# A change to a kernel

A Trainium2 kernel in raw Bass. Each change is traced through the code before it is run; then its result is given, and at the end why.

## The inputs

From the reference program:

~~~python
D_MODEL = 1024
BATCH = 1
SEQ = 1024
DEPTH = 1
PLE_DIM = 256
EPS = 1e-6
GLA_HEADS = 4
GLA_DK = 64
GLA_DV = 128
GLA_RANK = 16
GLA_TAU = 16.0
GLA_CHUNK = 64
GLA_WIDTH = GLA_HEADS * GLA_DV
NSA_HEADS = 8
NSA_KV_HEADS = 2
NSA_GROUP = NSA_HEADS // NSA_KV_HEADS
NSA_DH = 64
NSA_WIDTH = NSA_HEADS * NSA_DH
NSA_KVW = NSA_KV_HEADS * NSA_DH
CMP_LEN = 32
CMP_STRIDE = 16
CMP_HIDDEN = 2 * NSA_DH
SLC_BLOCK = 64
SLC_TOPN = 16
WINDOW = 512
Q_BLOCK = 128
N_BRANCH = 3
ROPE_THETA = 500000.0
ROPE_DIM = NSA_DH // 4
MIX_WIDTH = GLA_WIDTH + NSA_WIDTH
SPLIT_SIZES = [
    GLA_HEADS * GLA_DK,
    GLA_HEADS * GLA_DK,
    GLA_WIDTH,
    GLA_RANK,
    GLA_WIDTH,
    NSA_WIDTH,
    NSA_KVW, NSA_KVW,
    NSA_KVW, NSA_KVW,
    NSA_KVW, NSA_KVW,
    NSA_HEADS * N_BRANCH,
    NSA_WIDTH,
]
IN_WIDTH = int(sum(SPLIT_SIZES))
SPLIT_POINTS = [int(v) for v in np.cumsum(SPLIT_SIZES)[:-1]]
kernel_name = "hymba_gla_nsa_sandwich_ple"
_drawn_inputs = setup_inputs
def setup_inputs(seed: int = 0) -> dict:
    key = jax.random.key(seed)
    ks = jax.random.split(key, 24)
    f32 = jnp.float32
    def nrm(k, shape, scale):
        return jax.random.normal(k, shape, f32) * scale
    def gain(k, shape):
        return 1.0 + 0.01 * jax.random.normal(k, shape, f32)
    L = DEPTH
    return {
        "x": nrm(ks[0], (BATCH, SEQ, D_MODEL), 1.0),
        "p": nrm(ks[1], (DEPTH, BATCH, SEQ, PLE_DIM), 1.0),
        "pre_norm": gain(ks[2], (L, D_MODEL)),
        "w_in": nrm(ks[3], (L, D_MODEL, IN_WIDTH), D_MODEL ** -0.5),
        "gla_a_up": nrm(ks[4], (L, GLA_RANK, GLA_HEADS * GLA_DK), GLA_RANK ** -0.5),
        "gla_a_bias": nrm(ks[5], (L, GLA_HEADS * GLA_DK), 0.1),
        "gla_out_norm": gain(ks[6], (L, GLA_DV)),
        "cmp_pos_k": nrm(ks[7], (L, CMP_LEN, NSA_DH), 0.02),
        "cmp_w1_k": nrm(ks[8], (L, CMP_LEN * NSA_DH, CMP_HIDDEN), (CMP_LEN * NSA_DH) ** -0.5),
        "cmp_w2_k": nrm(ks[9], (L, CMP_HIDDEN, NSA_DH), CMP_HIDDEN ** -0.5),
        "cmp_pos_v": nrm(ks[10], (L, CMP_LEN, NSA_DH), 0.02),
        "cmp_w1_v": nrm(ks[11], (L, CMP_LEN * NSA_DH, CMP_HIDDEN), (CMP_LEN * NSA_DH) ** -0.5),
        "cmp_w2_v": nrm(ks[12], (L, CMP_HIDDEN, NSA_DH), CMP_HIDDEN ** -0.5),
        "w_out": nrm(ks[13], (L, MIX_WIDTH, D_MODEL), MIX_WIDTH ** -0.5),
        "post_norm": gain(ks[14], (L, D_MODEL)),
        "ple_proj": nrm(ks[15], (L, PLE_DIM, D_MODEL), PLE_DIM ** -0.5),
        "ple_gate": nrm(ks[16], (L, D_MODEL, D_MODEL), D_MODEL ** -0.5),
        "ple_norm": gain(ks[17], (L, D_MODEL)),
    }
def setup_inputs(seed=0):
    import zlib
    import numpy as np
    out = dict(_drawn_inputs(seed))
    spreads = {}
    factors = {'pre_norm': 4.432,
     'gla_out_norm': 46.924,
     'cmp_pos_k': 90.107,
     'cmp_pos_v': 157.159,
     'post_norm': 124.55,
     'ple_norm': 200.0,
     'gla_a_bias': 2.776}
    for name, (base, spread) in spreads.items():
        noise = np.random.default_rng([zlib.crc32(name.encode()), seed]).standard_normal(out[name].shape)
        drawn = base * np.exp(spread * noise) if base else spread * noise
        out[name] = __import__('jax').numpy.asarray(drawn.astype(out[name].dtype))
    for name, factor in factors.items():
        out[name] = (out[name] * factor).astype(out[name].dtype)
    return out
~~~

## The kernel

This version passes the check below. Parts that the changes do not touch are left out, as marked.

~~~python
from contextlib import ExitStack
import numpy as np
import concourse.bass as bass
from concourse import mybir
F32 = mybir.dt.float32
F32R = mybir.dt.float32r
BF16 = mybir.dt.bfloat16
U16 = mybir.dt.uint16
U32 = mybir.dt.uint32
ALU = mybir.AluOpType
ACT = mybir.ActivationFunctionType
FREE = mybir.AxisListType.X
P = 128
# ... lines 14 to 20 left out
CLEN, CSTR = 32, 16
# ... lines 22 to 39 left out
def shape_constants():
# ... lines 41 to 47 left out
    end = np.arange(P, dtype=np.float32) * CSTR + CLEN - 1
    angc = (end[:, None] * inv.astype(np.float32)).astype(np.float32)
# ... lines 50 to 66 left out
    for n, z in enumerate(LEVELS):
# ... lines 68 to 76 left out
def build_program(nc, a):
    chunks = chunk_plan()
    cidx = {c[0]: i for i, c in enumerate(chunks)}
# ... lines 80 to 167 left out
    XB = [sb(f"gla_x{i}", [P, 2, SEQ], F32, at) for i, at in enumerate((R7, R7 + 8192, R6))]
# ... lines 169 to 209 left out
    PSUM = ctx.enter_context(nc.psum_tensor("psum", [P, 8, 512], F32))
# ... lines 211 to 291 left out
    s_qtr = sem("qk_turned")
    s_qhi = sem("qk_hi")
    s_qlo = sem("qk_lo")
    s_qk = sem("scores")
# ... lines 296 to 345 left out
    def reader(c, b):
        name = chunks[c][0]
        if name in plain:
            return "A" if b % 2 == 0 else "D"
        return "A" if name in ("pgA", "pgB") else "D"
    order = [(c, b) for c in range(len(chunks)) for b in range(chunks[c][3])]
    read_count = {}
    n_read = {"A": 0, "D": 0}
# ... lines 354 to 357 left out
    def wait_read(eng, c, b):
        eng.wait_ge(s_eva if reader(c, b) == "A" else s_evd, read_count[c, b])
    def wait_chunk_read(eng, c):
        last = {reader(c, b): b for b in range(chunks[c][3])}
        for b in last.values():
            wait_read(eng, c, b)
# ... lines 364 to 370 left out
    for c, k in piece:
        used_count.append((used_count[-1] if used_count else 0) + (c > 0 and k < final_piece(c)))
    def wait_used(eng, i):
        c, k = piece[i]
        if k < final_piece(c):
            eng.wait_ge(s_wused, used_count[i])
        elif k == chunks[c][2] - 1:
            eng.wait_ge(s_bank, bank0[c + 1])
        else:
            eng.wait_ge(s_bank, bank0[c] + 4)
    def normed(t):
        return TMP[:, t]
    def w_hi(i):
        if i < KD:
            return AGH[:, i]
        late = i - (len(piece) - 2)
        return Wh[:, i % SPLIT] if late < 0 else WX[:, late, 0]
    def w_lo(i):
        if i < KD:
            return AGL[:, i]
        late = i - (len(piece) - 2)
        return Wl[:, i % SPLIT] if late < 0 else WX[:, late, 1]
    def w_in(i):
        return AGR[:, i] if i < KD else raw[:, i % RAW]
    def wait_loaded(eng, i):
        if i < KD:
            eng.wait_ge(s_ag[[lo <= i < hi for lo, hi in LOADS].index(True)], 48)
        else:
            eng.wait_ge(s_raw[i % RAW], 16 * ((i - KD) // RAW + 1))
    def turned_parts(u):
        lo, hi = GROUPS[min(u // 4, 2)]
        ks = [2 * (u % 4), 2 * (u % 4) + 1] if u < KD else [u - KD]
        return [(k, lo, hi, bank(3 + u % 5)[:, n * 256:n * 256 + (hi - lo) * P]) for n, k in enumerate(ks)]
    def halves(ap, z, first):
        v = ap.rearrange("p c (n z) -> p (c n) z", z=z)
        return v[:, :, 0:z // 2] if first else v[:, :, z // 2:z]
    def level_bank(lev, half, par):
        return 4 * (lev % 3 == 1 or lev == 6) + 2 * half + par
    qorder = ((3, 2, 1, 0, 4, 5, 6, 7), (7, 0, 6, 1, 5, 2, 4, 3))
    EARLY = 4
    TRING, ORING = 2, 2
    steps = [(kv, qt, br) for kv in range(NKV) for qt in qorder[kv] for br in range(3)]
    def head_column(g):
        return (g % 2 * 2 + g // 2) * P
    def span(qt, br):
        if br == 0:
            return 0, NCMP
        n = qt + 1 if br == 1 else min(qt + 1, WT)
        return (qt + 1 - n) * P, n * P
    units = []
    first_unit = []
    for s, (kv, qt, br) in enumerate(steps):
        first_unit.append(len(units))
        units += [(s, i) for i in range(-(-span(qt, br)[1] // P))]
    first_unit.append(len(units))
    scaler = ("P", "APAP", "VPAP")
    events, event_of = [], {}
    for s_, (kv_, qt_, br_) in enumerate(steps):
        for g_ in range(GRP if br_ else 1):
            event_of[s_, g_] = len(events)
            events.append((s_, g_))
    def masked_count(s, g):
        return sum(1 for t, h in events[:event_of[s, g] + 1] if steps[t][2])
    def turned_width(s):
        return GRP * P if steps[s][2] else 2 * P
    def compressed_count(s):
        return s // 3 + 1
    def bank_pair(s, g):
        return event_of[s, g] % 2 * 2
    def pair_freed(s, g):
        return events[event_of[s, g] - 2] if event_of[s, g] >= 2 else None
    def scores_at(s, g):
        nk = span(*steps[s][1:])[1]
        first = 128 if nk == 640 else 0
        b = bank_pair(s, g)
        return PSUM[:, b:b + 2].rearrange("p a b -> p (a b)")[:, first:first + nk], 512 - first
    def scaled_count(e, s):
        return sum(scaler[br].count(e) for _, _, br in steps[:s + 1])
    stacks = [("q", h, 0) for h in range(4)] + [("c", 0, 0)] + [("k", h, 0) for h in (0, 2, 1, 3)] \
        + [("q", 0, 1), ("k", 0, 1), ("q", 1, 1), ("k", 2, 1), ("q", 2, 1), ("k", 1, 1), ("q", 3, 1), ("k", 3, 1)]
    first_half, soon = 9, 13
    stack_bank = [4, 5, 0, 2, 4, 5, 4, 5, 4] + [5, 4, 5, 4] + [1, 3, 1, 3]
# ... lines 453 to 458 stand in the diff
        late = EARLY <= s // 3 < EARLY + 2 and s % 3 == 1
        return first_unit[s - 5 + late]
# ... lines 461 to 467 stand in the diff
        ops, after = {}, {}
        for k in range(KD):
            if k >= 2:
                ops["gate_hi", k] = "A", 630, 5
                after["gate_hi", k] = [("gate_mm", k - 3)]
                ops["gate_lo", k] = "G", 1310, 0
                after["gate_lo", k] = [("gate_hi", k)]
            if k < WHOLE:
                ops["gate_mm", k] = "P", 2880, 5
                after["gate_mm", k] = [("gate_lo", k)]
        for b in range(4):
            ops["gate_end", b] = "P", 680 * (KD - WHOLE) + 160, 5
            after["gate_end", b] = [("gate_lo", KD - 1)]
            ops["gate_z", b] = "V", 690, 0
            after["gate_z", b] = [("gate_end", b)]
            ops["first_mul", b] = "V", 680, 100
            after["first_mul", b] = []
            ops["gate_mul", b] = "V", 680, 0
            after["gate_mul", b] = [("gate_sig", 0), ("gate_z", 3)]
        ops["gate_sig", 0] = "A", 5320, 0
        after["gate_sig", 0] = [("gate_z", 2), ("first_mul", 3)]
        for u, (kind, _, half) in enumerate(stacks):
            before = [v for v in range(u) if stack_bank[v] == stack_bank[u]]
            late = 16 if u >= soon else 0
            ops["stack_turn", u] = "P", {"q": 600, "k": 1100, "c": 450}[kind], late
            after["stack_turn", u] = [("stack_lo", v) for v in before[-1:]]
            if u in stack_piece:
                after["stack_turn", u] += [("gate_mm", stack_piece[u])]
            elif half:
                after["stack_turn", u] += [("gate_end", 3), ("gate_z", gate_bank["nzB"].index(stack_bank[u]))]
            ops["stack_hi", u] = "A", {"q": 1200, "k": 600, "c": 280}[kind], late
            after["stack_hi", u] = [("stack_turn", u)]
            ops["stack_lo", u] = "V", {"q": 1390, "k": 690, "c": 290}[kind], late
            after["stack_lo", u] = [("stack_hi", u)]
        for s, step in enumerate(steps):
            nk = span(*step[1:])[1]
            freed = pair_freed(s, 0)
            after_pair = lambda f: [] if f is None else [("mask_max", GRP * f[0] + f[1]) if steps[f[0]][2] else ("csum", f[0])]
            reuse = ("turn", buffer_free(s) - 1)
            if step[2] == 0:
                ops["cscore", s] = "P", 600, s
                after["cscore", s] = after_pair(freed) + [("stack_lo", stacks_needed(step) - 1)]
                for kind, eng, dur, *deps in (("csum", "V", 680, ("cscore", s), reuse), ("cmask", "G", 670, ("csum", s)),
                                              ("cmax", "V", 400, ("cmask", s)), ("csub", "G", 610, ("cmax", s)),
                                              ("cexp", "A", 410, ("csub", s)), ("gate", "V", 620, ("cexp", s)),
                                              ("gates", "G", 200, ("gate", s)), ("cscale", "G", 610, ("gates", s))):
                    ops[kind, s] = eng, dur, s
                    after[kind, s] = deps + [("gate_mul", 3)] * (s == 3 * EARLY)
                continue
            for g in range(GRP):
                n = GRP * s + g
                ops["score", n] = "P", 0.86 * nk + 290, s
                after["score", n] = after_pair(pair_freed(s, g)) + [("stack_lo", stacks_needed(step) - 1)]
                ops["mask_max", n] = "V", 1.04 * nk + 158, s
                after["mask_max", n] = [("score", n), reuse]
                ops["exponent", n] = "A", 0.845 * nk + 375, s
                after["exponent", n] = [("mask_max", n)]
                e = scaler[step[2]][g]
                ops["scale" + e, n] = e if e != "P" else "G", {"V": 0.7, "A": 0.84, "P": 2.5}[e] * nk + {"V": 210, "A": 285, "P": 285}[e], s
                after["scale" + e, n] = [("gates", s)]
            ops["gate", s] = "V", 173, s
            after["gate", s] = [("exponent", GRP * s + GRP - 1)]
            ops["gates", s] = "G", 200, s
            after["gates", s] = [("gate", s)]
        for u, (s, i) in enumerate(units):
            j = s // 3
            few = steps[s][2] == 0
            ops["turn", u] = "P", 380 if few else 600, s
            after["turn", u] = ([("scale" + scaler[steps[s][2]][g], GRP * s + g) for g in range(GRP)]
                                if steps[s][2] else [("cscale", s)]) + [("low", u - TRING), ("stack_lo", soon - 1)]
            ops["high", u] = "A", 384 if few else 597, s
            after["high", u] = [("turn", u), ("values", u - 4)] + [("gate_lo", KD - 1) if u < 3 else ("gate_end", 3)] * (u < 4)
            ops["low", u] = "V", 418 if few else 686, s
            after["low", u] = [("high", u)] + [("gate_end", 3)] * (u < 4)
            ops["values", u] = "P", 690, s
            after["values", u] = [("low", u), ("output", j - ORING), ("gate_z", j if j < ORING else 3)]
        for j in range(2 * NT):
            ops["half", j] = "A", 600, 3 * j + 2
            after["half", j] = [("values", first_unit[3 * j + 3] - 1), ("output", j - 1)]
            ops["output", j] = "V", 1300, 3 * j + 2
            after["output", j] = [("half", j), ("gate_mul", 3)]
        kinds = ["values", "half", "output", "low", "high", "turn", "gate", "gates", "cmax", "cexp", "csub", "cmask", "cscale", "scaleV", "scaleA", "scaleP",
                 "exponent", "csum", "mask_max", "cscore", "score", "gate_z", "gate_mul", "first_mul", "gate_sig", "stack_lo", "stack_hi", "stack_turn",
# ... lines 551 to 561 stand in the diff
                e = ops[op][0]
                rest[op] = ops[op][1] + max([remaining(u) + hand.get(e + ops[u][0], 0) for u in users[op]], default=0)
# ... lines 564 to 590 stand in the diff
    def probs(s):
        kv, qt, br = steps[s]
        if br == 2 and s // 3 < EARLY:
            return PSL[:, (s // 3) % 2, :, 512:1024]
        return (PCM, PSL, PWN)[br][:, (s // 3) % 2]
    block = ctx.enter_context(nc.Block())
    @block.sync
    def _(sp):
        sp.dma_start(CT[:], a["consts"]).then_inc(s_const, 16)
        sp.dma_start(gpre[:], a["pre_norm"][0].rearrange("(k p) -> p k", p=P),
                     allow_slow_non_contiguous=True).then_inc(s_const, 16)
        def load_x(t):
            sp.dma_start(XN[:, t], a["x"][0, t * P:(t + 1) * P, :]).then_inc(s_x[t], 16)
        def load_rank_pieces(n):
            lo, hi = LOADS[n]
            rows, w = slice(lo * P, hi * P), a["w_in"][0]
            for at, col, size in ((0, NG_, 32), (32, GA, RANK), (48, NKC, 256)):
                sp.dma_start(AGR[:, lo:hi, at:at + size],
                             w[rows, col:col + size].rearrange("(k p) c -> p k c", p=P)).then_inc(s_ag[n], 16)
        def load_piece(i):
            c, k = piece[i]
            name = chunks[c][0]
            if i >= KD + RAW:
                sp.wait_ge(s_wlo, i - RAW + 1)
            dst, s_in = raw[:, i % RAW], s_raw[i % RAW]
            if name in wide:
                k, half = divmod(k, 2)
            rows = slice(k * P, (k + 1) * P)
            w = a["w_in"][0]
            if name[:2] in ("wo", "pg", "pp"):
                w = {"wo": a["w_out"], "pg": a["ple_gate"], "pp": a["ple_proj"]}[name[:2]][0]
                col = 512 * half
            else:
                col = {"gqk": GQ, "gv": GV_, "kv3": NKS, "nq": NQ_, "gz": GZ_, "nzA": NZ_, "nzB": NZ_}[name]
            sp.dma_start(dst, w[rows, col:col + 512]).then_inc(s_in, 16)
        load_x(0)
        load_x(1)
        for n in range(len(LOADS)):
            load_rank_pieces(n)
        for t in range(2, NT):
            load_x(t)
        sp.dma_start(GAU[32:32 + RANK, :], a["gla_a_up"][0]).then_inc(s_gau, 16)
        sp.dma_start(GBI[:], a["gla_a_bias"][0].rearrange("(c p) -> p c", p=P),
                     allow_slow_non_contiguous=True).then_inc(s_gau, 16)
        for i in range(KD, KD + RAW):
            load_piece(i)
        sp.wait_ge(s_wlo, KD)
        for n, (w1, w2, pe) in enumerate((("cmp_w1_k", "cmp_w2_k", "cmp_pos_k"),
                                          ("cmp_w1_v", "cmp_w2_v", "cmp_pos_v"))):
            for l in range(16):
                sp.dma_start(W1[:, n, l], a[w1][0, l * P:(l + 1) * P, :]).then_inc(s_small, 16)
            sp.dma_start(W2[:, n], a[w2][0]).then_inc(s_small, 16)
            sp.dma_start(PB[:, n], a[pe][0].rearrange("(l a) d -> (a d) l", a=2),
                         allow_slow_non_contiguous=True).then_inc(s_small, 16)
        sp.dma_start(GGN[:], a["gla_out_norm"][0].partition_broadcast(P)).then_inc(s_small, 16)
        for i in range(KD + RAW, piece0[cidx["woA"]]):
            load_piece(i)
            if i == piece0[cidx["gqk"]] + 6:
                sp.wait_ge(s_rt, 2)
                sp.dma_start(rrow, RT[0:1, :]).then_inc(s_rst, 16)
            if i == piece0[cidx["nzA"]] + 5:
                sp.wait_ge(s_o, NT)
                sp.wait_ge(s_rst, 16)
                sp.dma_start(RTZ[:], rrow[0].partition_broadcast(P)).then_inc(s_rtz, 16)
            if i == piece0[cidx["gv"]] + 4:
                sp.wait_ge(s_la, 4)
                sp.wait_ge(s_gtr, 1)
                sp.dma_start(GM[:], a["gla_masks"].rearrange("p (l j) -> p l j", j=P)).then_inc(s_gm, 16)
            if i == piece0[cidx["nzB"]] + 4:
                sp.wait_ge(s_qtr, 4)
                sp.dma_start(MK[:], a["masks"]).then_inc(s_mk, 16)
        sp.wait_ge(s_pv, len(units))
        for i in range(piece0[cidx["woA"]], len(piece)):
            load_piece(i)
            n = i - piece0[cidx["woA"]] - RAW
            if n == 0:
                sp.dma_start(PR[:], a["p"][0, 0].rearrange("(t p) d -> p t d", p=P)).then_inc(s_pin, 16)
            elif 0 < n <= NT:
                sp.dma_start(H[:, n - 1], a["x"][0, (n - 1) * P:n * P, :]).then_inc(s_h, 16)
            elif n == NT + 1:
# ... lines 671 to 686 left out
    def _(pe):
# ... lines 688 to 696 left out
        def project_rank(group, k):
# ... lines 698 to 701 left out
            for m, (c0, c1) in enumerate(CUTS):
# ... lines 703 to 712 left out
        def keep_busy(n):
            for _ in range(n):
                pe.matmul(bank(0)[:, 0:256], ident, CT[:, 0:256], start=True, stop=True)
        keep_busy(4)
        for t in range(2):
            pe.wait_ge(s_x[t], 16)
            for u in range(4):
                for k, _, _, out in turned_parts(u):
# ... lines 721 to 745 left out
        def project(name, tokens, ready=None, begin=0, first_order=None, between={}):
            c = cidx[name]
            _, moving, kt, banks, _ = chunks[c]
            cuts = [(m * P, (m + 1) * P) for m in range(4)]
            for k in range(kt):
# ... lines 751 to 756 left out
                for b in range(4 * col, 4 * col + 4) if name in wide else range(banks):
# ... lines 758 to 773 left out
                    for n, (lhs, rhs) in enumerate(ops):
# ... lines 775 to 805 left out
        def compressed():
            pe.wait_ge(s_ch, 1)
            for n in range(2):
                for kv in range(NKV):
                    mm = pe.matmul(bank(4 + n)[0:NCMP, kv * DH:(kv + 1) * DH], HCT[:, n, kv * 64:kv * 64 + NCMP],
                                   W2[:, n], start=True, stop=True)
            for kv in range(NKV):
                mm = pe.matmul(bank(5)[64:64 + NCMP, kv * DH:(kv + 1) * DH], HCT[:, 1, kv * 64:kv * 64 + NCMP],
# ... lines 814 to 952 left out
        def stack_turn(u):
            kind, h, half = stacks[u]
# ... lines 955 to 972 left out
            if kind == "c":
                for kv in range(NKV):
                    for r in (slice(0, 64), slice(64, 128)):
                        mm = pe.matmul(bank(stack_bank[u])[r, kv * 64:kv * 64 + NCMP], KCN[0:NCMP, kv],
# ... lines 977 to 984 left out
        def compressed_scores(s):
            kv, qt, _ = steps[s]
            wait_pair(s, 0)
            pe.wait_ge(s_qlo, stacks_needed(steps[s]))
            for g in range(GRP):
                mm = pe.matmul(bank(bank_pair(s, 0))[:, g * P:(g + 1) * P], QS[:, kv * GRP + g, qt * P:(qt + 1) * P],
                               KC[:, kv].rearrange("p a j -> p (a j)"), start=True, stop=True)
            mm.then_inc(s_cqk, 1)
        def scores(n):
            s, g = divmod(n, GRP)
            kv, qt, br = steps[s]
# ... lines 996 to 999 left out
            lhs = QS[:, kv * GRP + g, qt * P:(qt + 1) * P]
            out, cut = scores_at(s, g)
            for c0, c1 in ((0, min(cut, nk)), (cut, nk)):
                if c0 < c1:
                    ks = slice(k0 + c0, k0 + c1)
                    h = (br - 1) * NKV + kv
# ... lines 1006 to 1008 left out
        def turn(u):
            s, i = units[u]
            kv, qt, br = steps[s]
            if i == 0:
                for e in sorted(set(scaler[br])):
# ... lines 1014 to 1016 left out
            else:
                pe.wait_ge(s_qlo, soon)
# ... lines 1019 to 1028 left out
        def values(u):
            s, i = units[u]
            kv, qt, br = steps[s]
            first = br == 0
            last = u + 1 == len(units) or (units[u + 1][0] // 3 != s // 3)
            j = s // 3
            if first and j >= ORING:
                pe.wait_ge(s_oev, j - ORING + 1)
            elif first:
                wait_read(pe, cidx["nzB"], gate_bank["nzB"].index(6 + j))
            pe.wait_ge(s_plo, u + 1)
            out = bank(6 + j % ORING)
            if br == 0:
                for par in range(2):
                    cols = slice(256 * par, 256 * par + 256)
                    pe.matmul(out[:, cols], VC[:, kv, par], PTh[:, u % 4, 0:256], start=(par == 0), stop=False)
                    mm = pe.matmul(out[:, cols], VC[:, kv, par], PTl[:, u % 4, 0:256], start=False, stop=False)
                mm.then_inc(s_pv, 1)
                return
            v = VS[:, span(qt, br)[0] // P + i, br - 1, kv]
            pe.matmul(out, v, PTh[:, u % 4], start=False, stop=False)
            pe.matmul(out, v, PTl[:, u % 4], start=False, stop=last).then_inc(s_pv, 1)
        for kind, n in timeline:
# ... lines 1052 to 1057 left out
            elif kind == "values":
                values(n)
# ... lines 1060 to 1122 left out
    def _(act):
# ... lines 1124 to 1169 left out
        def read_out(c, banks=None):
            name = chunks[c][0]
            for b in banks or range(chunks[c][3]):
                ps, done = bank(b), bank0[c] + b + 1
                mine = reader(c, b) == "A"
# ... lines 1175 to 1256 left out
        def split_chunk(name, between, start=0):
            c = cidx[name]
            for k in range(start, chunks[c][2]):
                split_hi(piece0[c] + k)
                for job in between.get(k, ()):
# ... lines 1262 to 1296 left out
        def stack_hi(u):
            kind, h, half = stacks[u]
# ... lines 1299 to 1309 left out
        def exponent(n):
            s, g = divmod(n, GRP)
            kv, qt, br = steps[s]
# ... lines 1313 to 1342 left out
        for kind, n in timeline:
# ... lines 1344 to 1368 left out
        def output_work(name, between, start=0):
            c = cidx[name]
            for k in range(start, chunks[c][2]):
                split_hi(piece0[c] + k)
                for job in between.get(k, ()):
# ... lines 1374 to 1411 left out
    def _(pool):
# ... lines 1413 to 1462 left out
        def gates(s):
            kv, qt, br = steps[s]
            n = slice(GRP * s, GRP * s + GRP)
            pool.wait_ge(s_rcp, s + 1)
            pool.tensor_tensor(RG[:, n], RG[:, n], GT[:, qt, kv * GRP:(kv + 1) * GRP, br], ALU.mult).then_inc(s_rg, 1)
# ... lines 1468 to 1478 left out
        for kind, n in timeline:
# ... lines 1480 to 1517 left out
    def _(dve):
# ... lines 1519 to 1554 left out
        def read_out(c, banks=None):
            name = chunks[c][0]
            for b in banks or range(chunks[c][3]):
                ps, done = bank(b), bank0[c] + b + 1
                mine = reader(c, b) == "D"
                if not mine:
                    continue
                if name in plain:
                    dve.wait_ge(s_bank, done)
                    if name in ("gv", "nq"):
                        out = GV[:, b] if name == "gv" else NQ[:, b].rearrange("p h d -> p (h d)")
                        dve.tensor_scalar(out, ps, st[:, 2, b:b + 1], None, ALU.mult).then_inc(s_evd, 1)
                        continue
# ... lines 1568 to 1582 left out
                elif name == "ag":
# ... lines 1584 to 1587 left out
                    if m == 0:
                        dve.tensor_tensor(AG[0:48, cols], ps[0:48], RT[0:48, cols], ALU.mult).then_inc(s_evd, 1)
                        continue
                    for kv in range(NKV):
                        r = slice(64 * kv, 64 * kv + 64)
                        ins = dve.tensor_tensor(DC[0:64, m - 1, kv, cols], ps[r], RT[r, cols], ALU.mult)
# ... lines 1594 to 1790 left out
        def stack_lo(u):
            kind, h, half = stacks[u]
# ... lines 1793 to 1827 left out
        def mask_max(n):
            s, g = divmod(n, GRP)
            kv, qt, br = steps[s]
# ... lines 1831 to 1838 left out
        def gate_over_sum(s):
            kv, qt, br = steps[s]
# ... lines 1841 to 1862 left out
        def output_tile(j):
            kv, qt, _ = steps[3 * j]
# ... lines 1865 to 1875 left out
            z = NZ[:, 2 * kv:2 * kv + 2, qt * P:(qt + 1) * P]
            dve.tensor_tensor(z, z, OT[:], ALU.mult).then_inc(s_nend, 1)
        for kind, n in timeline:
# ... lines 1879 to 1986 left out
~~~

## The check

Each version is built for the chip and then run in the instruction-level simulator with its race detector on. The run must end, and the outputs must be finite and agree with the reference within bounds. A version can fail by a data race, a semaphore race, a deadlock, NaN or inf, wrong values, a read of memory that it has not written, or a refusal by the build. The simulator fills memory that was never written with NaN and refuses most reads of bytes that still belong to an earlier tile. The race detector takes semaphore waits and drains, with what follows from them, as order. Queue order serves between TensorE's matmuls and transposes, except in the row-tile case below; on another engine it does not order a compute instruction's write after an earlier compute instruction's read, whatever the distance. It also counts as data races, when nothing orders them, two engines on one PSUM bank and 32-partition quadrant, reads included; two matmuls from different row tiles of one tiling mode into one bank and quadrant; and two Pool instructions in which different Q7 cores both read or both write the same 16 partitions, the cores being counted from each operand's start partition. A wait on an engine's compute instruction covers its earlier compute instructions. Most reads of SBUF or PSUM bytes last written under another tensor's name are refused, padding included.

## Change 1, to the kernel above

~~~diff
--- before.py
+++ after.py
@@ -453,6 +453,7 @@
     stack_piece = {9: 1, 10: 1, 11: 3, 12: 3}
     gate_bank = {"nzA": (1, 3, 0, 2), "nzB": (6, 7, 1, 3)}
     WHOLE = 5
+    ROUNDS = 8
     def buffer_free(s):
         if s < 6:
             return 0
@@ -461,7 +462,7 @@
     def stacks_needed(step):
         kv, qt, br = step
         if qt >= NT // 2:
-            return len(stacks) if kv else soon
+            return len(stacks)
         last = [("q", 2 * kv + 1, 0), ("c", 0, 0) if br == 0 else ("k", (br - 1) * NKV + kv, 0)]
         return max(stacks.index(x) for x in last) + 1
     def attention_timeline():
@@ -551,11 +552,11 @@
                  "gate_lo", "gate_hi", "gate_mm", "gate_end"]
         overlap = {"P": 162, "V": 83, "A": 103, "G": 28}
         hand = {"PV": 37, "PA": 36, "VP": 55, "AP": 55, "GP": 80, "AV": 32, "VA": 35, "VG": 80, "AG": 80, "GV": 60, "GA": 60}
+        after = {op: [d for d in after[op] if d in ops] for op in ops}
         users = {op: [] for op in ops}
         for op in ops:
             for d in after[op]:
-                if d in ops:
-                    users[d].append(op)
+                users[d].append(op)
         rest = {}
         def remaining(op):
             if op not in rest:
@@ -564,27 +565,36 @@
             return rest[op]
         for op in reversed(list(ops)):
             remaining(op)
-        queue = {k: sorted(n for kind, n in ops if kind == k) for k in kinds}
-        free, end, line = {"P": 0, "V": 3000, "A": 3000, "G": 0}, {}, []
-        while len(line) < len(ops):
-            best = None
-            for rank, kind in enumerate(kinds):
-                if not queue[kind]:
-                    continue
-                op = kind, queue[kind][0]
-                deps = [d for d in after[op] if d in ops]
-                if any(d not in end for d in deps):
-                    continue
-                eng, dur, s = ops[op]
-                start = max([free[eng] - overlap[eng]] + [end[d] + hand.get(ops[d][0] + eng, 0) for d in deps])
-                key = (start - 0.002 * rest[op], start, s, rank)
-                if best is None or key < best[0]:
-                    best = key, op
-            (_, start, _, _), op = best
-            eng, dur, _ = ops[op]
-            free[eng] = end[op] = start + dur
-            queue[op[0]].pop(0)
-            line.append(op)
+        def lay(backwards, rank, weight):
+            needs = users if backwards else after
+            queue = {k: sorted((n for kind, n in ops if kind == k), reverse=backwards) for k in kinds}
+            free, end, line = {} if backwards else {"V": 3000, "A": 3000}, {}, []
+            while len(line) < len(ops):
+                best = None
+                for kind in kinds:
+                    op = kind, queue[kind][0] if queue[kind] else None
+                    if op[1] is None or any(d not in end for d in needs[op]):
+                        continue
+                    eng = ops[op][0]
+                    start = max([free.get(eng, 0) - overlap[eng]]
+                                + [end[d] + hand.get(eng + ops[d][0] if backwards else ops[d][0] + eng, 0)
+                                   for d in needs[op]])
+                    key = start + weight * rank[op], start
+                    if best is None or key < best[0]:
+                        best = key, op
+                (_, start), op = best
+                free[ops[op][0]] = end[op] = start + ops[op][1]
+                queue[op[0]].pop(0)
+                line.append(op)
+            return end, line
+        end, line = lay(False, {op: -rest[op] for op in ops}, 0.002)
+        shortest = max(end.values()), line
+        for _ in range(ROUNDS):
+            back, _ = lay(True, {op: -end[op] for op in ops}, 0.02)
+            whole = max(back.values())
+            end, line = lay(False, {op: whole - back[op] for op in ops}, 0.02)
+            shortest = min(shortest, (max(end.values()), line), key=lambda x: x[0])
+        line = shortest[1]
         return line
     timeline = attention_timeline()
     scaled = {"V": s_normd, "A": s_norma, "P": s_norm}
~~~

### Trace

1. Hunks in order.
 - Hunk 1 adds `ROUNDS = 8`, a Python constant.
 - Hunk 2 makes `stacks_needed` return `len(stacks)` = 17 for every `qt >= 4`; kv 0 used 13. It touches the `s_qlo` waits in the score code and the `("stack_lo", ...)` edges.
 - Hunk 3 filters `after` to existing ops and simplifies `users`.
 - Hunk 4 replaces one forward list schedule by `lay`, run forward, then eight times backward and forward, keeping the shortest `line`. It touches the emission order on PE, ACT, DVE and Pool. No buffer, bank, shape or semaphore is new.

2. The filter. Old code skipped absent dependencies at two places (`if d in ops`, `deps = [...]`). Now they are dropped once, among them `("gate_mm", -1)` for `gate_hi` 2, `("turn", -1)` for steps below 6, `("low", u - 2)` for u = 0 and 1. `rest` uses `users`, whose entries are the same. No edge disappears.

3. Does `lay` run to its end? `op = kind, queue[kind][0] if queue[kind] else None` parses as a pair whose second member is conditional; `op[1] is None` skips empty kinds, and 0 is not None. Forward: queues ascend and `needs = after`. Backward: queues descend and `needs = users`. The reverse of any complete forward line is a legal backward line, so the edges together with the kind order have no cycle, and a greedy order cannot get stuck. `free.get(eng, 0)` gives P and G 0, as before. A negative first start (0 - 162) does no harm. `min(..., key=lambda x: x[0])` never compares lists. Every line returned is complete.

4. Which orders are kept? Each kind is still emitted in ascending n, and every edge in `after` still has its producer earlier in one global line. If each wait matches an edge, kind order, or something finished earlier, the line itself is a witness against deadlock. What may move is the interleaving of different kinds on one engine. The dropped tie break (`s, rank`) only picks among ready ops.

5. Hunk 2 against the banks. `bank_pair` gives 0 or 2, and `scores_at` takes banks b and b+1. At qt = 3, nk = 512 and first = 0, so only bank 0 or 2 is touched. At qt = 4, nk = 640 and first = 128, columns 128 to 768, so bank 1 or 3 is touched. Stacks 13 to 16 use banks 1, 3, 1, 3. Under the old 13, could a wide score meet `stack_hi` or `stack_lo` on bank 1? The old return did not exclude it by itself. With 17, `pe.wait_ge(s_qlo, stacks_needed(steps[s]))` in `compressed_scores` covers all stacks; the corresponding line of `scores` is left out, but the schedule edge `("stack_lo", stacks_needed(step) - 1)` is now 16. The change orders more, not less. `qorder[0]` = 3, 2, 1, 0, 4..., so the four earlier kv 0 groups stay on banks 0 and 2.

6. Does waiting for 17 close a cycle? Stack 13 (bank 1) depends on `("gate_end", 3)` and `gate_z` index 2; stack 14 on index 3; 15 and 16 on stacks 13 and 14. `gate_end` needs `gate_lo` 7, whose chain reaches `gate_mm` 4 through `gate_hi` 7. None of these depends on an attention step at qt >= 4. No cycle appears, and `gate_z` of banks 1 and 3 precedes the wide scores too.

7. Early bank sharing: stacks 2 and 3 use banks 0 and 2. First step (0, 3, 0): `last` is q1 (index 1) and c (index 4), so 5 stacks are required, and kind order puts stacks 2 and 3 inside that count. Closed by `return max(stacks.index(x) for x in last) + 1`.

8. Probability buffers. For s = 13 (j = 4, br 1), `late` is 1 and `first_unit[s - 5 + late]` is `first_unit[9]`, so turns through step 8 are finished. Step 8 is the window of j = 2, which `probs` keeps in `PSL[:, 0, :, 512:1024]`; the wide j = 4 write comes after it. `high` depends on `values` u-4, matching `PTh[:, u % 4]`; `turn` on `low` u-2, matching `TRING = 2`; `values` on `output` j-2, matching `s_oev`. These edges survive any schedule.

9. A shared counter: `scaled` maps "P" to `s_norm`, and `scaled_count("P", s)` counts the compressed step (scaler "P") together with two per masked step. On Pool, `cscale` and `scaleP` are different kinds with no edge between them. Could `cscale` of step 3j+3 precede a `scaleP` of step 3j+2, so that the count is met one scale too soon and a turn reads an unscaled tile? `gates` is one kind, so `gates(3j+2)` precedes `gates(3j+3)`, and scaleP is ready first. Its start is at most free[G] - 28 or the same gate end, while `cscale` cannot start before its own `gates` end on Pool. So only the 0.02 rank term could reverse them. In the backward line, turns descend, so `turn` of step 3j+3 is laid before that of 3j+2; `cscale(3j+3)` becomes ready earlier there and normally gets the smaller `back`, hence the larger forward rank. scaleP wins. The reverse pair, `scaleP(3j+1)` ahead of `cscale(3j)`, is disfavoured in the same way. The exact line cannot be formed by hand, so this remains a possible race, not a shown one.

10. SP loads. At nzB+4 the queue waits `s_qtr` >= 4 before MK and pieces 5 to 7. Could PE sit on `gate_end` before `stack_turn` 3? Turns 0 to 3 use banks 4, 5, 0, 2 with no predecessors, so they are ready at 0; `gate_end` needs the whole `gate_lo` chain. At equal readiness only gate_mm 0 and 1 compete, and those need no late piece. `gate_mm` 4 needs piece 4, which is loaded before that wait. No hang follows.

11. Other counters. `s_rcp` uses s+1 with `gate` as one kind; `RG[:, n]` has its own columns for each step, so interleaving does not reuse them. `masked_count` follows event order, which is ascending `mask_max` n. `s_plo`, `s_pv` and `s_cqk` each follow one printed kind. DVE and ACT bodies are mostly left out; their scratch reuse across kinds cannot be judged.

12. Weighing. Construction, dependency order and bank reuse hold. The riskiest access is a wide kv 0 score into banks 1 and 3, closed by `return len(stacks)`. The remaining exposure is a cross-kind order that an omitted body relied on, or the `s_norm` count of step 9; the latter would appear as a data race. The forecast is a pass.

Verdict before the run: it passes the check (chance of passing: 73 in 100).

### Result

The version passed the check. It also gave the right result on a Trainium2 chip.

## Why change 1 passed

A near version failed with a data race:

~~~text
PsumBankConflict: PSUM bank conflict (core 0): Activation READ(psum) and the earlier PE WRITE(psum) both use PSUM bank 3, partitions 0-31, and nothing orders them: the earlier instruction is PE instruction #2279 and engine Activation is only synchronized with PE instructions through #2273.
Prior Instruction I-3277 :  PE Matmult out=[dt.float32@psum_set+1536:[[4096, 128], [1, 384]]] in=[dt.float32r@kT_115_set+1536:[[8192, 128], [1, 384]], dt.float32r@qT_hi_lo_114_set+768:[[8192, 128], [1, 128]]] start_tensor_calc=False stop_tensor_calc=True tile_size=(128, 128) tile_position=(0, 0)  update:S[scores]++1
[cut]
~~~

From that version to this one:

~~~diff
--- before.py
+++ after.py
@@ -463,5 +463,5 @@
         kv, qt, br = step
         if qt >= NT // 2:
-            return len(stacks) if kv else soon
+            return len(stacks)
         last = [("q", 2 * kv + 1, 0), ("c", 0, 0) if br == 0 else ("k", (br - 1) * NKV + kv, 0)]
         return max(stacks.index(x) for x in last) + 1
~~~

The weak point is PSUM banks 1 and 3, shared by stacks 13 to 16 and by wide kv 0 scores. `stacks_needed` fixes how many stacks must be finished before a score may write. The old value for kv 0 at `qt >= 4`, `soon` = 13, leaves those four out; `return len(stacks)` asks for 17. It feeds the `("stack_lo", stacks_needed(step) - 1)` edge and the `s_qlo` wait in `compressed_scores`; the wait in `scores` is left out.

The near version differs in that line alone, so it had the new scheduler with 13. Its PE write increments `scores`, starts at 1536 (bank 3) and is 384 wide. The query offset 768 is head 0, qt 6. Branch 1 there has 896 keys, cut at 512, leaving 384. The event number is 6 × 9 + 1 = 55, giving banks 2 and 3. It is a kv 0 score. The Activation read is likely `stack_hi` of stack 14 or 16: it is synchronized only through #2273, so score #2279 could overwrite a turned stack not yet read.

The message supplies the rule: two engines on one bank and partitions need an order. The older passing kernel also had `soon`, with the former scheduler; what ordered the pair there is not printed.

The trace in hindsight. The forecast was right, and for the right cause: step 5 asked whether a wide score could meet `stack_hi` on these banks under 13 and closed it with 17. The near run showed bank 3, which step 5 also lists as touched by wide scores. Step 9 is false in "only the 0.02 rank term could reverse them": the first `lay` call uses weight 0.002, and its line can be the one kept as `shortest`. Step 9's `s_norm` doubt stayed open as a guess about the formed line; the pass settles it for the schedule built here. Step 11's unseen DVE and ACT scratch is settled the same way. Step 5 rested partly on the left-out wait in `scores`.

To carry over. When a scheduler that interleaves instruction kinds is changed, check that each PSUM bank shared between kinds has a dependency and a wait covering every earlier user, not a count that was enough under the former order.
